# A change to a kernel

A Trainium2 kernel in raw Bass. Each change is traced through the code before it is run; then its result is given, and at the end why.

## The inputs

From the reference program:

~~~python
D_MODEL = 2048
BATCH = 1
SEQ = 512
DEPTH = 1
CHUNK = 64
N_PREV_CHUNKS = 8
BAND = N_PREV_CHUNKS + 1
REL_CLIP = 128
A_HEADS = 8
A_HEAD_DIM = 128
A_WIDTH = A_HEADS * A_HEAD_DIM
LRU_WIDTH = 512
LRU_BLOCKS = 8
LRU_BLOCK_DIM = LRU_WIDTH // LRU_BLOCKS
CONV_WIDTH = 4
LRU_C = 8.0
N_MEM = 256
C_HEADS = 4
C_HEAD_DIM = 128
C_WIDTH = C_HEADS * C_HEAD_DIM
MIX_WIDTH = A_WIDTH + LRU_WIDTH + C_WIDTH
IN_WIDTH = 3 * A_WIDTH + 2 * LRU_WIDTH + C_WIDTH
N_BRANCHES = 3
PEER_HEADS = 8
N_KEYS = 128
N_EXPERTS = N_KEYS * N_KEYS
PEER_QDIM = 256
PEER_HALF = PEER_QDIM // 2
PEER_TOPK = 16
TOK_BLOCK = 128
EPS = 1e-6
NEG = -1e30
kernel_name = "hybrid_chunk_attn_rglru_memxattn_peer"
~~~

The reference program's inputs, by name, type and shape:

~~~text
x: float32 [1, 512, 2048]
mem: float32 [1, 256, 2048]
norm1_g: float32 [2048]
w_in: float32 [2048, 4608]
attn_q_norm_g: float32 [128]
attn_k_norm_g: float32 [128]
rel_bias: float32 [8, 257]
conv_w: float32 [4, 512]
conv_b: float32 [512]
lru_wa: float32 [8, 64, 64]
lru_ba: float32 [512]
lru_wx: float32 [8, 64, 64]
lru_bx: float32 [512]
lru_lambda: float32 [512]
mem_norm_g: float32 [2048]
w_mem_kv: float32 [2048, 1024]
xq_norm_g: float32 [128]
xk_norm_g: float32 [128]
w_gate: float32 [2048, 6144]
b_gate: float32 [6144]
w_branch: float32 [2048, 2048]
w_o: float32 [2048, 2048]
norm2_g: float32 [2048]
w_peer_q: float32 [2048, 2048]
peer_keys: float32 [8, 2, 128, 128]
peer_u: float32 [16384, 2048]
peer_v: float32 [16384, 2048]
~~~

## The kernel

This version passes the check below. Parts that the changes do not touch are left out, as marked.

~~~python
from contextlib import ExitStack
import concourse.bass as bass
import numpy as np
from concourse import mybir
F32 = mybir.dt.float32
U32 = mybir.dt.uint32
F32R = mybir.dt.float32r
ALU = mybir.AluOpType
ACT = mybir.ActivationFunctionType
AX_X = mybir.AxisListType.X
P = 128
D = 2048
KC = D // P
S = 512
TT = S // P
# ... lines 16 to 18 left out
HA = 8
HC = 4
# ... lines 21 to 45 left out
SLOTS = 4
T_MK = 0
T_MV = T_MK + HC
T_LRU = T_MV + 4
# ... lines 50 to 53 left out
T_MIX = T_QC + HC + LC
# ... lines 55 to 59 left out
S_MIX = T_MIX - T_LRU
# ... lines 61 to 77 left out
A_MIX, A_WO, A_PQ = 64, 16, 16
A_ALL = A_MIX + A_WO + A_PQ
A_GATES = A_MIX - 4
A_N = 4
RINGS = 16 * (T_LRU // SLOTS)
QUIET = 10
A_SLOTS = 6
# ... lines 85 to 95 left out
NH = HA + HC
ORDER = (0, 2, 1, 3)
FILLS = 4 * (HC + LC)
def fills():
    before, behind, n = [[] for _ in range(NH)], [[] for _ in range(NH)], 2
    for h in range(NH):
# ... lines 102 to 104 left out
        for _ in range(2 if h < 6 or h == NH - 1 else 1):
# ... lines 106 to 117 left out
    def loop(self, turn, per, first=0):
# ... lines 119 to 126 left out
    def wait(self, n=None):
        n = self.start + (self.n if n is None else n)
        self.eng.wait_ge(self.sem, n if self.turn is None else self.turn * self.per + n)
def hybrid_block(nc, x_t, mem_t, g1, g2, gmem, head_g, w_memk, w_memv, w_qk, w_lru_in, w_v, rel_rev,
                 lru_w, lru_vec, w_mix, b_gate, w_o, w_pq, keys, w_exp, u_rows, v_rows, out_t):
    ctx = ExitStack()
    with ctx:
# ... lines 134 to 152 left out
        MK, MV, TZ, Z = 18448, 19472, 20496, 22544
        base = -(-nc.sbuf_base // 64) * 64
        def place(name, kib, dims, dt=F32):
            return nc.alloc_sbuf_tensor_at(name, [P, *dims], dt, offset=base + int(kib * 1024))
        xT = place("xT", 0, [KC, S])
        hT = place("hT", 32, [KC, S])
        ring = [place(f"ring{i}", 64 + 8 * i, [16, P]) for i in range(SLOTS)]
        arena = place("arena", 96, [Z + 4096])
        p_hi = place("p_hi", 80, [16, P], F32R)
        p_lo = place("p_lo", 88, [16, P], F32R)
        norm_hi = place("norm_hi", 0, [KC, S], F32R)
        norm_lo = place("norm_lo", 32, [KC, S], F32R)
        rext = place("rext", 180.0625, [EXT])[0:HA, :]
        mix_hi_b = place("mix_hi_b", 160, [KC, TM], F32R)
        mix_hi_a = place("mix_hi_a", 190.5, [KC, P], F32R)
        mix_lo = [place("mix_lo_a", 96, [HA, S], F32R), place("mix_lo_b", 152, [LC, S], F32R),
                  place("mix_lo_c", 144, [HC, S], F32R)]
        w_hi = [place(f"w_hi{i}", 80 + 16 * i, [16, P], F32R) for i in range(2)]
        w_lo = [place(f"w_lo{i}", 88 + 16 * i, [16, P], F32R) for i in range(2)]
        h_hi = place("h_hi", 32, [KC, S], F32R)
        h_lo = place("h_lo", 112, [KC, TM], F32R)
        h_tok = place("h_tok", 32, [KC, S])[:, :, TM:]
        x_tok = place("x_tok", 182, [KC, P])
        g_acc = place("g_acc", 32, [KC, S])[:, :, TM:]
        x_acc2 = place("x_acc2", 182, [KC, P])
        ohA = [place("ohA", 0, [KC, S])[:, HT * i:HT * i + HT, TM:] for i in range(2)]
        row_at = (136, 140, 190.5, 194.5)
        ohB = [place(f"ohB{i}", row_at[i], [HT, P]) for i in range(4)]
        wt = [place(f"wt{i}", (144, 164.5)[i], [NKEYS, TB]) for i in range(2)]
        act_hi = [place("act_hi", 154, [JG, ND], F32R)[:, :, :], place("act_hi2", 32, [KC, S], F32R)[:, 0:JG, 0:TM]]
        act_lo = [place("act_lo", 144, [JG, ND], F32R)[:, :, :], place("act_lo2", 32, [KC, S], F32R)[:, JG:, 0:TM]]
        act_in = [place("act_in", 144, [JG, ND])[:, :, :], place("act_in2", 32, [KC, S])[:, JG:, 0:TM]]
        wg = [place("wg", 164, [NTB, JG * TB])[:, :, :], place("wg2", 112, [NTB, JG * TB])[:, :, :]]
        whole_row = [place(f"grow{i}", (136, 190.5, 174)[i], [KC, P]) for i in range(W_BUFS)]
        grow = [whole_row[i // 2][:, 8 * (i % 2):8 * (i % 2) + 8, :].rearrange("p a n -> p (a n)") for i in range(4)]
        g_both = place("g_both", 201.75, [PAIRS, 2], U32)
        g_w = place("g_w", 202.75, [PAIRS])
        g_dot = place("g_dot", 203.25, [PAIRS])
        g_twice = place("g_twice", 203.25, [PAIRS])
        g_more = place("g_more", 203.75, [PAIRS])
        g_act = place("g_act", 203.75, [PAIRS])
        g_one = place("g_one", 201, [PAIRS], U32)
        half_rows = [w.rearrange("r (a n) -> (r a) n", a=2) for w in (u_rows, v_rows)]
        gel = [place(f"gel{i}", 198.5 + 1.25 * i, [ND]) for i in range(2)]
        rst = [place(f"rst{i}", 201 + 0.375 * i, [3, TB]) for i in range(2)]
        x_h = place("x_h", 144, [D])
        x_of = place("x_of", 180.75, [PAIRS])
        x_wof = place("x_wof", 181.25, [PAIRS])
        x_idx = place("x_idx", 190.25, [NX])
        x_w = place("x_w", 204.75, [NX])
        x_one = place("x_one", 190, [NX], U32)
        x_dot = place("x_dot", 198.5, [NX])
# ... lines 205 to 213 stand in the diff
        x2_tok = place("x2_tok", 136, [D])
        x_a = place("x_a", 190.5, [KC, P])
        h_pre = place("h_pre", 190.5, [D])
        kys_a = place("kys_a", 190.5, [2 * PH, NKEYS])
        sq_tok = place("sq_tok", 184, [S])
        q_tok = place("q_tok", 184, [S])
        q_feat = place("q_feat", 186, [4, P])
        sc_a = place("sc_a", 136, [4, 4, NKEYS])
        cand_a = place("cand_a", 188.5, [2, TOPK, TOPK])
        pick_a = place("pick_a", 190.5, [2, 2 * TOPK, TOPK])
        route_a = place("route_a", 198.5, [3, PH, TOPK])
        sv_a = place("sv_a", 200, [2, 2, TOPK])
        si_a = place("si_a", 200.25, [2, 2, TOPK], U32)
        fpos_a = place("fpos_a", 200.5, [2, TOPK], U32)
        fa_a = place("fa_a", 200.625, [2 * TOPK], U32)
        fb_a = place("fb_a", 200.75, [2 * TOPK], U32)
        fv_a = place("fv_a", 200.875, [2, TOPK])
        top_a = place("top_a", 201, [PH])
        sum_a = place("sum_a", 201.0625, [PH])
        ss_a = place("ss_a", 201.125, [4])
        root_a = place("root_a", 201.1875, [2])
        def at(offset, *dims):
            n = int(np.prod(dims))
            v = arena[:, offset:offset + n]
            if len(dims) == 1:
                return v
            names = "abcd"[:len(dims)]
            return v.rearrange(f"p ({' '.join(names)}) -> p {' '.join(names)}", **dict(zip(names[1:], dims[1:])))
        memT = at(QM, KC, MEM)
        xsq = at(KV, KC, S)
        msq = at(QC, KC, MEM)
        qT = at(QM, HA, S)
        kT = at(KV, HA, S)
        vA = at(KV + 4096, TT, HA * DH)
        qkc = at(QC, HC, S)
        gl = at(GL, LC, S)
        xl = at(XL, LC, S + TAPS - 1)
        mk = at(MK, HC, MEM)
        mv = at(MV, MT, HC * DH)
        rt = [at(Z + 1024 * i, S) for i in range(2)]
        sq = [at(Z + 1024 * i + 512, S) for i in range(2)]
        lw = at(TZ, 2, LC, P)
        xc = at(KV + 4096, LC, S)
        rg = at(KV + 6144, LC, S)
        ig = at(XL, LC, S)
        la = at(Z + 2048, LC, S)
        lr = at(TZ + 1536, S)
        fill_sq = [place(f"fill_sq{i}", 199.0625 + 2 * i, [S]) for i in range(2)]
        tb = at(TZ, HA, 2 * P)
        s_at = [P * q * (q + 1) // 2 for q in range(TT + 1)]
        s_sb = [at(Z + s_at[TT] * e, s_at[TT]) for e in range(2)]
        pT = [at(Z + 2 * s_at[TT] + (0, 512, 896, 1152)[kt], (TT - kt) * P) for kt in range(TT)]
# ... lines 266 to 278 left out
        qp = at(GL, SLOTS, S)
        sc = at(XL, SLOTS, TG, NKEYS)
# ... lines 281 to 301 left out
        x_dram = nc.dram_tensor("x_tokens", [NX, D], F32).ap()
        x2_dram = nc.dram_tensor("x2_tokens", [P, D], F32).ap()
        gel_dram = nc.dram_tensor("gelus", [NKEYS, P, ND], F32).ap()
        slot_in = [sem(f"slot_in{i}") for i in range(SLOTS)]
# ... lines 306 to 315 left out
        quarter_hi, quarter_lo = sem("quarter_hi"), sem("quarter_lo")
# ... lines 317 to 328 left out
        class Attention:
            def __init__(self, n):
                self.staged_q = sem(f"{n}_staged_q")
                self.staged_v = sem(f"{n}_staged_v")
                self.scores = sem(f"{n}_scores")
                self.taken = sem(f"{n}_taken")
# ... lines 335 to 341 left out
        heads = Attention("heads")
# ... lines 343 to 372 left out
        a_high, a_low, a_done = sem("a_high"), sem("a_low"), sem("a_done")
        a_in = slot_in + [sem(f"a_in{i}") for i in range(SLOTS, A_SLOTS)]
        a_branch = sem("a_branch")
        a_diag, a_bias = sem("a_diag"), sem("a_bias")
        a_turned, a_moved, a_wo, a_root, a_pre = sem("a_turned"), sem("a_moved"), sem("a_wo"), sem("a_root"), sem("a_pre")
        a_q_turned, a_q_feat, acc_in = sem("a_q_turned"), sem("a_q_feat"), sem("acc_in")
        dve_step, pool_step = sem("dve_step"), sem("pool_step")
        def band_s(e, q):
            return s_sb[e][:, s_at[q]:s_at[q + 1]]
        def cross_s(e, q):
            return s_sb[e][:, MEM * q:MEM * (q + 1)]
        def head_place(t, k):
            return arena[:, bass.ds((4 * t + k) * S + (t // 4) * (QC - 2 * HA * S), S)]
        def landed(eng, tile):
            eng.wait_ge(slot_in[tile % SLOTS], 16 * (tile // SLOTS + 1))
        block = ctx.enter_context(nc.Block())
        @block.sync
        def _(sync):
            def load(tile, src):
                if tile >= SLOTS:
                    sync.wait_ge(tile_done, tile - SLOTS + 1)
                slot = ring[tile % SLOTS][:, :, :].rearrange("p a b -> p (a b)")
                sync.dma_start(slot, src).then_inc(slot_in[tile % SLOTS], 16)
            def row(w, n):
                return w[bass.ds(n, 1)].rearrange("a p n -> p (a n)")
            for q in range(4):
                sync.dma_start(memT[:, 4 * q:4 * q + 4, :], mem_t[:, 4 * q:4 * q + 4, :]).then_inc(mem_in[q], 16)
            load(0, w_memk[0])
            for q in range(4):
                if q == 2:
                    load(T_MK + 1, w_memk[1])
                sync.dma_start(xT[:, 4 * q:4 * q + 4, :], x_t[:, 4 * q:4 * q + 4, :]).then_inc(x_in[q], 16)
            for k in range(2, HC):
                load(T_MK + k, w_memk[k])
            for k in range(4):
                load(T_MV + k, w_memv[k])
            sync.wait_ge(zeroed, 2)
            for side in range(2):
                for half in range(2):
                    sl = slice(64 * half, 64 * half + 64)
                    sync.dma_start(lw[sl, side, :, sl], lru_w[side, half]).then_inc(lw_in, 16)
            def load_half(slot, src):
                sync.dma_start(ring[slot][:, :, :].rearrange("p a b -> p (a b)"), src).then_inc(pair_in[slot], 16)
            for k in range(2):
                sync.wait_ge(tile_done, T_MV + k + 1)
                load_half(k, w_lru_in[k])
            def load_pairs(w, split, first, turns):
                with sync.Fori(0, turns) as t:
                    for k in range(2):
                        sync.wait_ge(quarter_lo, 8 * t + 4 * (split + k + 1))
                        load_half(k, row(w, 2 * t + first + k))
            load_pairs(w_lru_in, 0, 2, LC // 2 - 1)
            load_pairs(w_qk, S_QK - 2, 0, N_QK // 2)
            load_pairs(w_v, S_V - 2, 0, 4)
# ... lines 427 to 458 stand in the diff
                load_half(k, w_o[k])
            sync.wait_ge(tile_done, T_WO - 1)
            for q in range(4):
                sync.dma_start(xT[:, 4 * q:4 * q + 4, 0:TM], x_t[:, 4 * q:4 * q + 4, 0:TM]).then_inc(x_in[q], 16)
            load_pairs(w_o, S_WO, 2, KC // 2 - 1)
            for m_slot in range(2):
                sync.wait_ge(quarter_lo, 4 * (S_WO + KC - 1 + m_slot))
                sync.dma_start(ring[m_slot][:, :, :].rearrange("p a b -> p (a b)"), w_pq[m_slot]).then_inc(raw_in[m_slot], 16)
            def load_tile(n, src, slot, number=None):
                sync.wait_ge(split_lo, n - 1 if number is None else number)
                sync.dma_start(ring[slot][:, :, :].rearrange("p a b -> p (a b)"), src).then_inc(raw_in[slot], 16)
            def load_expert(n, slot):
                e, first_v = n - E_R, n - R_TAIL
                if n < R_V:
                    at_row = 2 * JG * (e // JG) + e % JG
                elif n < R_TAIL:
                    at_row = 2 * JG * LAG + n - R_V
                else:
                    at_row = 2 * JG * (first_v // JG) + JG + first_v % JG
                load_tile(n, w_exp[at_row], slot, parts_split(n - 2))
            def store_gelu(e, b):
                sync.wait_ge(u_gelu, e + 1)
                sync.dma_start(gel_dram[bass.ds(e, 1)].rearrange("a p n -> p (a n)"), gel[b][:, :]).then_inc(gel_out[b], 16)
            def query_loads(t, first, last):
                for k in range(6):
                    if k == 0 and not first:
                        store_gelu(2 * t - 1, 1)
                    if k == 3:
                        store_gelu(2 * t, 0)
                    n, slot = 6 * t + k + 3, (k + 3) % 2
                    if k < 2:
                        load_tile(n, row(w_pq, 4 * t + k + 2), slot)
                    elif k == 2:
                        load_tile(n, row(w_exp, 2 * t + 1), slot)
                    elif last:
                        load_expert(n, slot)
                    elif k < 5:
                        load_tile(n, row(w_pq, 4 * t + k + 1), slot)
                    else:
                        load_tile(n, row(w_exp, 2 * t + 2), slot)
            load_tile(2, w_exp[0], 0)
            query_loads(0, True, False)
            with sync.Fori(1, PH // 2 - 1) as t:
                query_loads(t, False, False)
            query_loads(PH // 2 - 1, False, True)
            def store_and_load(n, b):
                store_gelu(n - E_R - 1, (b + 1) % 2)
                load_expert(n + 3, (b + 1) % 2)
            for j in range(N_U1):
                store_and_load(R_U1 + j, j % 2)
            def store_table(block, b):
                sync.wait_ge(tab_copied, min(8 * block + 8, TAB_PARTS))
                sync.dma_start(table_dram[bass.ds(block, 1)].rearrange("a p n -> p (a n)"),
# ... lines 512 to 520 left out
            def load_weights(g, a, pieces=range(W_PIECES)):
                blocks = NTB // W_PIECES
                for p in pieces:
                    of = slice(blocks * p, blocks * (p + 1))
# ... lines 525 to 581 left out
        def _(pool):
# ... lines 583 to 590 left out
            def low_part(slot, number):
                for q in range(4):
                    part = slice(4 * q, 4 * q + 4)
                    pool.wait_ge(quarter_hi, 4 * number + q + 1)
                    nc.gpsimd.tensor_tensor(p_lo[:, part, :], ring[slot][:, part, :], p_hi[:, part, :].bitcast(F32),
                                            ALU.subtract).then_inc(quarter_lo, 1)
# ... lines 597 to 606 left out
            def v_stage(h):
                if h < HA:
                    nc.gpsimd.tensor_copy(vs[h % 2], vA[:, :, h * DH:(h + 1) * DH]).then_inc(heads.staged_v, 1)
                else:
                    j = h - HA
                    nc.gpsimd.tensor_copy(vs[h % 2][:, 0:MT, :], mv[:, :, j * DH:(j + 1) * DH]).then_inc(heads.staged_v, 1)
            def fill_low(i):
                number, q = S_QC + 1 + i // 4, i % 4
                if number == S_MIX:
                    return
                part = slice(4 * q, 4 * q + 4)
                pool.wait_ge(quarter_hi, 4 * number + q + 1)
                nc.gpsimd.tensor_tensor(p_lo[:, part, :], ring[number % 2][:, part, :], p_hi[:, part, :].bitcast(F32),
                                        ALU.subtract).then_inc(quarter_lo, 1)
# ... lines 621 to 631 left out
            pool.wait_ge(heads.scores, TT)
            q_stage(2)
            fill_low(1)
            for h in range(NH):
                for i in FILL_BEHIND[h]:
                    fill_low(i)
                if h + 3 < NH:
                    if h + 1 < HA:
                        pool.wait_ge(heads.scores, TT * (h + 2))
                    else:
                        pool.wait_ge(heads.scores, TT * HA + TT * (h + 2 - HA))
                    q_stage(h + 3)
                if h + 2 < NH:
# ... lines 645 to 649 left out
                if h + 1 < NH:
# ... lines 651 to 664 left out
            for a in range(A_ALL):
                pool.wait_ge(a_high, 2 * a + 2)
                i = 3 * (a // 16) + (a % 16 - 6) // 4 + 2
                if a < A_MIX and a % 16 in (6, 10, 14) and i < 12:
                    bias_diagonal(i)
            def low_quarters(m):
                number = S_MIX + m
                pool.wait_ge(quarter_lo, 4 * number)
                for q in range(4):
                    part = slice(4 * q, 4 * q + 4)
                    pool.wait_ge(quarter_hi, 4 * number + q + 1)
                    nc.gpsimd.tensor_tensor(p_lo[:, part, :], ring[number % 2][:, part, :], p_hi[:, part, :].bitcast(F32),
                                            ALU.subtract).then_inc(quarter_lo, 1)
# ... lines 678 to 688 left out
            def low(n, b):
                pool.wait_ge(split_hi, n + 1)
                nc.gpsimd.tensor_tensor(w_lo[b][:, :, :], ring[b][:, :, :], w_hi[b][:, :, :].bitcast(F32),
# ... lines 692 to 694 left out
            for q in range(4):
                part = slice(4 * q, 4 * q + 4)
                nc.gpsimd.tensor_tensor(w_lo[0][:, part, :], ring[1][:, part, :], w_hi[0][:, part, :].bitcast(F32), ALU.subtract
                                        ).then_inc(second_lo if q < 3 else split_lo, 1)
            pool.wait_ge(third_hi, 1)
            nc.gpsimd.tensor_tensor(w_lo[0][:, 0:4, :], ring[0][:, 0:4, :], w_hi[0][:, 0:4, :].bitcast(F32), ALU.subtract
# ... lines 701 to 710 left out
            for k in range(NS):
                part, of = slice(NX * k, NX * k + NX), slice(NX * k, NX * k + NX)
# ... lines 713 to 737 left out
        def _(act_e):
# ... lines 739 to 741 left out
            for dst, src in ((vecs[:, 0:KC], g1), (vecs[:, KC:2 * KC], g2),
                             (hgain[:, :], head_g), (bgate[:, :], b_gate), (lvec[:, :, :], lru_vec)):
                act_e.dma_start(dst, src).then_inc(vec_in, 16)
# ... lines 745 to 752 left out
            for m in range(MT):
                ins = f(root[:, m:m + 1], bank[6 + m][:, 0:1], ACT.Sqrt, scale=1.0 / D, bias=eps[:, 0:1])
# ... lines 755 to 762 left out
            for k in range(HC):
# ... lines 764 to 773 left out
                if k == 1:
                    act_e.wait_ge(norm_ss, 3)
                    f(rtx, bank[6][:, :], ACT.Sqrt, scale=1.0 / D, bias=eps[:, 0:1]).then_inc(norm_rt, 1)
# ... lines 777 to 782 left out
            def high_part(slot, number, tiles, used, quarters=range(4)):
                act_e.wait_ge(pair_in[slot], 16 * tiles)
                for q in quarters:
# ... lines 786 to 789 left out
                    part = slice(4 * q, 4 * q + 4)
                    f(p_hi[:, part, :], ring[slot][:, part, :]).then_inc(quarter_hi, 1)
            act_e.wait_ge(tile_done, T_MV + 3)
            act_e.wait_ge(pair_in[0], 16)
            for q in range(4):
                f(p_hi[:, 4 * q:4 * q + 4, :], ring[0][:, 4 * q:4 * q + 4, :]).then_inc(quarter_hi, 1)
# ... lines 796 to 840 left out
            act_e.wait_ge(rel_moved, 32)
            act_e.dma_start(tb, bass.AP(rel_dram, P - 1, [[HA * EXT - 1, P], [EXT, HA], [1, 2 * P]])).then_inc(rel_moved, 16)
            for half in range(2):
                for n in range(3):
                    two_ahead(T_V + 4 * half + n)
                act_e.wait_ge(tile_done, T_V + 4 * half + 4)
                for m in range(TT):
                    f(vA[:, m, 512 * half:512 * half + 512], bank[4 * half + m][:, :]).then_inc(v_copied, 1)
                if half == 0:
                    two_ahead(T_V + 3)
            def exps(h):
                e = h % 2
                for i in range(TT):
                    if h < HA:
                        q = ORDER[i]
                        act_e.wait_ge(heads.shifted, TT * h + i + 1)
                        f(band_s(e, q), band_s(e, q), ACT.Exp, bias=nmax[:, e, q:q + 1],
                          accum_out=ssum[:, e, q:q + 1]).then_inc(heads.exped, 1)
                    else:
                        act_e.wait_ge(heads.shifted, TT * HA + TT * (h - HA) + (i + 1 if i < 2 else TT))
                        f(cross_s(e, i), cross_ps[i], ACT.Exp, bias=nmax[:, e, i:i + 1], scale=SCALE,
                          accum_out=ssum[:, e, i:i + 1]).then_inc(heads.exped, 1)
            def copies(h):
                if h <= HA:
                    act_e.wait_ge(heads.mixed, h)
                else:
                    act_e.wait_ge(heads.mixed, HA + h - HA)
                if h < HA:
                    for kt in range(TT):
                        act_e.wait_ge(heads.turned, TT * h + (TT if kt else 1))
                        f(pT[kt], t_ps[kt]).then_inc(heads.probsT, 1)
                else:
                    for kt in range(MT):
                        act_e.wait_ge(heads.turned, TT * HA + MT * (h - HA) + (MT if kt else 1))
                        f(pTc[kt], bank[4 + kt][:, :]).then_inc(heads.probsT, 1)
            def fill_high(i):
                number, k = S_QC + 1 + i // 4, i // 4
                if number < S_MIX:
                    high_part(number % 2, number, number // 2 + 1, T_LRU + number, (i % 4,))
                elif i % 4 == 3:
                    act_e.wait_ge(tile_done, T_MIX)
                if i % 4 == 3:
                    if 2 <= k < HC + 2:
                        act_e.wait_ge(qc_ok, k - 1)
                    elif k >= HC + 2:
                        act_e.wait_ge(gl_ok, k - HC - 1)
                    if k < HC:
                        f(qkc[:, k, :], fill_ps[k % 2]).then_inc(acc_copied, 1)
                        f(fill_sq[k % 2][:, :], fill_ps[k % 2], ACT.Square).then_inc(qc_sq, 1)
                    else:
                        f(fill_sq[k % 2][:, :], fill_ps[k % 2], ACT.Gelu_apprx_tanh).then_inc(gl_gelu, 1)
                if i % 4 == 2 and 1 <= k <= HC:
                    act_e.wait_ge(qc_ss, k)
# ... lines 894 to 907 stand in the diff
            for h in range(2):
                exps(h)
                fill_high(h)
            for h in range(NH):
                copies(h)
                if h == NH - 1:
                    a_high_part(0)
                for i in FILL_BEFORE[h]:
                    fill_high(i)
                if h + 2 < NH:
                    exps(h + 2)
                for i in FILL_BEHIND[h]:
                    fill_high(i)
            def four(b):
                return bank[b][:, :].rearrange("p (t j) -> p t j", t=4)
            def a_sigmoid(i):
                act_e.wait_ge(a_bias, i + 1)
                if i >= 3:
                    act_e.wait_ge(merged_ok, i // 3)
                f(sig_a[:, i % 3, :], bank[i % 3][:, :], ACT.Sigmoid).then_inc(gate_ok, 1)
            def a_merged_high(g):
                act_e.wait_ge(a_turned, g + 1)
                f(norm_hi[:, 4 * g:4 * g + 4, TM:], four((6, 7, 0, 5)[g])).then_inc(m_hi_ok, 1)
            def a_second(i):
                act_e.wait_ge(a_wo, i + 1)
                f(x2_tok[:, S * i:S * i + S], bank[1 + i][:, :]).then_inc(x2_ok, 1)
                f(sq_tok[:, :], bank[1 + i][:, :], ACT.Square, accum_out=ss_a[:, i:i + 1]).then_inc(x2_ok, 1)
            def a_queries(j):
                act_e.wait_ge(a_done, A_MIX + A_WO + 4 * j + 4)
                if j:
                    act_e.wait_ge(a_q_turned, j)
                f(q_tok[:, :], bank[1 + j % 2][:, :]).then_inc(pq_copied, 1)
            def a_queries_turned(j):
                act_e.wait_ge(a_q_turned, j + 1)
                if j:
                    act_e.wait_ge(pq_scores, j)
                f(q_feat[:, :, :], four(3)).then_inc(a_q_feat, 1)
            def a_score_copy(j):
                act_e.wait_ge(pq_scores, j + 1)
                if j == 0:
                    act_e.wait_ge(a_moved, 48)
                    act_e.wait_ge(a_pre, 2)
                f(sc_a[:, j, :, :], four(4)).then_inc(sc_copied, 1)
            def a_token_copy(g):
                act_e.wait_ge(tok_mm, g + 1)
                f(h_tok[:, 4 * g:4 * g + 4, :], four(6 + g % 2)).then_inc(tok_copied, 1)
            for a in range(A_ALL):
                if a:
                    a_high_part(a)
                if a < A_MIX + 2 and a >= 5 and (a - 2) % 4 == 3 and (a - 2) // 4 % 4 < 3:
                    a_sigmoid(3 * ((a - 2) // 16) + (a - 2) // 4 % 4)
                if a == A_GATES + 2:
                    for g in range(3):
                        a_merged_high(g)
                if a == A_MIX + 2:
                    a_merged_high(3)
                if a >= A_MIX + 5 and a <= A_MIX + 17 and (a - A_MIX - 5) % 4 == 0:
                    a_second((a - A_MIX - 5) // 4)
                if a == A_MIX + 17:
# ... lines 967 to 969 left out
                    f(root_a[:, 0:1], root_a[:, 1:2], ACT.Sqrt, scale=1.0 / D, bias=eps[:, 0:1]).then_inc(a_root, 1)
# ... lines 971 to 980 left out
            act_e.wait_ge(a_done, A_ALL)
            high_part(S_MIX % 2, S_MIX, S_MIX // 2 + 1, T_LRU + S_MIX)
# ... lines 983 to 988 left out
            act_e.wait_ge(a_low, 2 * A_ALL)
            branch_copies(0)
            def next_tile(c, b, quarters=range(4)):
                high_part((b + 1) % 2, 4 * c + S_MIX + b + 1, 2 * c + (S_MIX + b + 1) // 2 + 1, 4 * c + T_MIX + b + 1,
# ... lines 993 to 1033 left out
            f(w_hi[1][:, :, :], ring[0][:, :, :]).then_inc(split_hi, 1)
            act_e.wait_ge(raw_in[1], 16)
            act_e.wait_ge(tile_done, T_PQ)
            f(w_hi[0][:, :, :], ring[1][:, :, :]).then_inc(split_hi, 1)
            def third_high(q):
# ... lines 1039 to 1042 left out
                part = slice(4 * q, 4 * q + 4)
                f(w_hi[0][:, part, :], ring[0][:, part, :]).then_inc(third_hi if q < 3 else split_hi, 1)
            act_e.wait_ge(norm_ss, 4)
            f(root[:, 0:TG], bank[6][:, 0:TG], ACT.Sqrt, scale=1.0 / D, bias=eps[:, 0:1]).then_inc(norm_rt, 1)
# ... lines 1047 to 1055 left out
            def high_ahead(n, b):
                act_e.wait_ge(raw_in[b], n * 8 + (32 - 8 * b))
                f(w_hi[b][:, :, :], ring[b][:, :, :]).then_inc(split_hi, 1)
# ... lines 1059 to 1114 left out
            def table_block(t, b, first, parts=8):
# ... lines 1116 to 1120 left out
                elif b:
# ... lines 1122 to 1135 left out
            def high_half(n, b, half):
                part = slice(half * (KC // 2), (half + 1) * (KC // 2))
                f(w_hi[b][:, part, :], ring[b][:, part, :]).then_inc(split_hi, 1)
# ... lines 1139 to 1185 left out
        def _(dve):
# ... lines 1187 to 1294 left out
                        lru_factors(k)
                    if t == 2:
                        lru_scan(k)
            dve.wait_ge(rel_moved, 48)
            v.memset(tb[0:CHUNK, :, 2 * P - CHUNK:], NEG).then_inc(bias_ok, 1)
            dve.wait_ge(bias_ok, 1)
            def shift(e, q, row, scale, done):
                step(v.reduce_max(smax[:, e, q:q + 1], row, AX_X))
                v.tensor_scalar(nmax[:, e, q:q + 1], smax[:, e, q:q + 1], scale, None, ALU.mult).then_inc(done, 1)
            def take(h):
                e = h % 2
                if h >= HA:
                    for q in range(TT):
                        dve.wait_ge(heads.scores, TT * HA + TT * (h - HA) + (q + 1 if q < 2 else TT))
                        shift(e, q, cross_ps[q], -SCALE, heads.shifted)
                    return
                if h >= 2:
                    dve.wait_ge(heads.turned, TT * (h - 1))
                for i, q in enumerate(ORDER):
                    dve.wait_ge(heads.scores, TT * h + max(i + 1, 2))
                    near = max(q - 1, 0) * P
                    w = (q + 1) * P
                    row = band_s(e, q)
                    if near:
                        st.did(v.tensor_scalar(row[:, 0:near], band_ps[q][:, 0:near], SCALE, tb[:, h, 0:1], ALU.mult, ALU.add))
                    v.scalar_tensor_tensor(out=row[:, near:w], in0=band_ps[q][:, near:w], scalar=SCALE,
                                           in1=tb[:, h, 2 * P - (w - near):], op0=ALU.mult, op1=ALU.add
                                           ).then_inc(heads.taken, 1)
                    if near:
                        st.wait()
                    dve.wait_ge(heads.taken, TT * h + i + 1)
                    shift(e, q, row, -1.0, heads.shifted)
            def scale(h):
                e = h % 2
                for i in range(TT):
                    q = ORDER[i] if h < HA else i
                    s_q = band_s(e, q) if h < HA else cross_s(e, q)
                    dve.wait_ge(heads.exped, TT * h + i + 1)
                    step(v.reciprocal(rinv[:, e, q:q + 1], ssum[:, e, q:q + 1]))
                    v.tensor_scalar(s_q, s_q, rinv[:, e, q:q + 1], None, ALU.mult).then_inc(heads.probs, 1)
            def put(h):
                j = h if h < HA else h - HA
                dve.wait_ge(heads.mixed, h + 1)
                v.tensor_scalar((qT if h < HA else qkc)[:, j, :], bank[4][:, :], 1.0, None, ALU.mult).then_inc(heads.out, 1)
            def fill_end(i):
                k = i // 4
                if i % 4 == 2 and 1 <= k <= HC:
                    r = fill_sq[(k - 1) % 2][:, :]
                    dve.wait_ge(qc_rt, k)
                    step(v.reciprocal(r, r))
                    v.scalar_tensor_tensor(out=qkc[:, k - 1, :], in0=qkc[:, k - 1, :], scalar=hgain[:, 2:3], in1=r,
                                           op0=ALU.mult, op1=ALU.mult).then_inc(qc_ok, 1)
                if i % 4 == 3 and k >= HC:
# ... lines 1348 to 1354 stand in the diff
                    dve.wait_ge(a_high, 2 * a + half + 1)
                    v.tensor_tensor(lo[:, part], raw[:, part], hi[:, part].bitcast(F32), ALU.subtract).then_inc(a_low, 1)
            take(0)
            scale(0)
            take(1)
            for h in range(NH):
                if h + 2 < NH:
                    take(h + 2)
                if h + 1 < NH:
                    scale(h + 1)
                else:
                    a_low_part(0)
                put(h)
                for i in FILL_BEFORE[h] + FILL_BEHIND[h]:
                    fill_end(i)
            dve.wait_ge(gl_ok, LC)
            dve.wait_ge(heads.out, HA + HC)
            def a_split(a):
                for k in (2 * a, 2 * a + 1):
                    v.tensor_copy(mix_hi_a[:, k, :], branches[k][:, TM:]).then_inc(branch_high, 1)
                for k in (2 * a, 2 * a + 1):
                    dve.wait_ge(branch_high, k + 1)
                    v.tensor_tensor(branch_lo[k][:, TM:], branches[k][:, TM:], mix_hi_a[:, k, :].bitcast(F32), ALU.subtract
                                    ).then_inc(a_branch, 1)
            def a_weigh(nb, b):
                dve.wait_ge(a_done, 16 * nb + (16 if b else 15))
                dve.wait_ge(gate_ok, 3 * nb + b + 1)
                v.tensor_tensor(sig_a[:, b, :], sig_a[:, b, :], bank[3 + b][:, :], ALU.mult).then_inc(y_used, 1)
            def a_merge(nb):
                dve.wait_ge(y_used, 3 * nb + 3)
                step(v.tensor_tensor(sig_a[:, 0, :], sig_a[:, 0, :], sig_a[:, 1, :], ALU.add))
                v.tensor_tensor(m_tok[:, S * nb:S * nb + S], sig_a[:, 0, :], sig_a[:, 2, :], ALU.add).then_inc(merged_ok, 1)
            def a_merged_low(g):
                part = slice(4 * g, 4 * g + 4)
                dve.wait_ge(m_hi_ok, g + 1)
                v.tensor_tensor(norm_lo[:, part, TM:], bank[(6, 7, 0, 5)[g]][:, :].rearrange("p (t j) -> p t j", t=4),
                                norm_hi[:, part, TM:].bitcast(F32), ALU.subtract).then_inc(m_ready, 1)
            def a_norm():
                dve.wait_ge(x2_ok, 8)
                v.reduce_sum(root_a[:, 1:2], ss_a[:, :], AX_X).then_inc(a_root, 1)
                dve.wait_ge(a_root, 2)
                step(v.reciprocal(root_a[:, 0:1], root_a[:, 0:1]))
                for half in range(2):
                    part = slice(D // 2 * half, D // 2 * (half + 1))
                    v.tensor_scalar(h_pre[:, part], x2_tok[:, part], root_a[:, 0:1], None, ALU.mult).then_inc(a_pre, 1)
                for c in range(KC):
                    dve.wait_ge(h2_hi, 4 * (c // 4) + 4)
                    v.scalar_tensor_tensor(out=norm_lo[:, c, TM:], in0=bank[(5, 6, 7, 0)[c // 4]][:, (c % 4) * P:(c % 4 + 1) * P],
                                           scalar=vecs[:, KC + c:KC + c + 1], in1=norm_hi[:, c, TM:].bitcast(F32),
                                           op0=ALU.mult, op1=ALU.subtract).then_inc(h2_ready, 1)
            for a in range(A_ALL):
                if a:
                    a_low_part(a)
# ... lines 1408 to 1414 left out
                if a >= 16 and a % 16 == 0 and a <= A_MIX:
                    a_weigh(a // 16 - 1, 0)
                if a >= 16 and a % 16 == 1 and a <= A_MIX + 1:
# ... lines 1418 to 1420 left out
                if a == A_MIX + 2:
                    a_merged_low(3)
                if a == A_MIX + A_WO + 1:
                    a_norm()
            def best16(groups):
# ... lines 1426 to 1429 left out
                for half in (slice(0, 8), slice(8, 16)):
# ... lines 1431 to 1487 left out
            halves = [slice(half * (KC // 2), (half + 1) * (KC // 2)) for half in range(2)]
# ... lines 1489 to 1529 left out
            def low_quarter(m, q):
                number, part = S_MIX + m, slice(4 * q, 4 * q + 4)
                dve.wait_ge(quarter_hi, 4 * number + q + 1)
                v.tensor_tensor(p_lo[:, part, :], ring[number % 2][:, part, :], p_hi[:, part, :].bitcast(F32), ALU.subtract
                                ).then_inc(quarter_lo, 1)
# ... lines 1535 to 1566 left out
            dve.wait_ge(quarter_lo, 4 * (S_MIX + QUIET))
# ... lines 1568 to 1586 left out
            v.tensor_tensor(w_lo[1][:, :, :], ring[0][:, :, :], w_hi[1][:, :, :].bitcast(F32), ALU.subtract).then_inc(split_lo, 1)
# ... lines 1588 to 1604 left out
            for q in range(1, 4):
                part = slice(4 * q, 4 * q + 4)
# ... lines 1607 to 1611 left out
                v.tensor_tensor(w_lo[0][:, part, :], ring[0][:, part, :], w_hi[0][:, part, :].bitcast(F32), ALU.subtract
# ... lines 1613 to 1655 left out
            def low(b, number):
                dve.wait_ge(split_hi, number)
                v.tensor_tensor(w_lo[b][:, :, :], ring[b][:, :, :], w_hi[b][:, :, :].bitcast(F32), ALU.subtract
# ... lines 1659 to 1691 left out
            def low_half(b, n, half):
                part = slice(half * (KC // 2), (half + 1) * (KC // 2))
                dve.wait_ge(split_hi, parts_split(n, half))
                v.tensor_tensor(w_lo[b][:, part, :], ring[b][:, part, :], w_hi[b][:, part, :].bitcast(F32), ALU.subtract
# ... lines 1696 to 1703 left out
            def add_outputs(n, q):
                dve.wait_ge(tile_done, n + T_PQ + 1)
                two = slice(2 * q, 2 * q + 2)
# ... lines 1707 to 1814 left out
        def _(pe):
            def mm(out, lhsT, rhs, start=True, stop=True):
                return nc.tensor.matmul(out, lhsT, rhs, start=start, stop=stop)
            def project(n, out, rhs):
                landed(pe, n)
                for k in range(KC):
                    ins = mm(out, ring[n % SLOTS][:, k, :], rhs(k), start=(k == 0), stop=(k == KC - 1))
# ... lines 1822 to 1846 left out
            for c in range(KC):
                pe.wait_ge(mem_h, c + 1)
                ins = mm(bank[0][:, 0:MEM], ring[0][:, c, :], memT[:, c, :], start=(c == 0), stop=(c == KC - 1))
# ... lines 1850 to 1867 left out
            for n in range(4):
                landed(pe, T_MV + n)
                w = ring[n][:, :, :].rearrange("p (c a) b -> p c (a b)", c=4)
# ... lines 1871 to 1879 left out
            def project_split(number, out, r_hi, r_lo, between=None):
                for q in range(4):
                    pe.wait_ge(quarter_lo, 4 * number + q + 1)
# ... lines 1883 to 1920 left out
            for half in range(2):
                if half:
                    pe.wait_ge(head_rt, HC + N_QK)
                for n in range(4):
                    wh, wl = (w[:, :, :].rearrange("p (c a) b -> p c (a b)", c=4) for w in (p_hi, p_lo))
                    for c in range(4):
                        pe.wait_ge(quarter_lo, 4 * (S_V + 4 * half + n) + c + 1)
                        for m in range(TT):
                            if half == 0 and n == 0 and c == 0:
                                pe.wait_ge(head_sq, HC + N_QK - TT + m + 1)
                            tok = slice(m * P, (m + 1) * P)
# ... lines 1932 to 1936 left out
            def head_scores(h):
                if h < HA:
                    pe.wait_ge(heads.staged_q, h + 1)
                    pe.wait_ge(heads.taken, TT * h)
                    for q in ORDER:
                        mm(band_ps[q], qs[h % 2][:, q * P:(q + 1) * P], kT[:, h, 0:(q + 1) * P]).then_inc(heads.scores, 1)
                else:
                    j = h - HA
                    pe.wait_ge(heads.staged_q, HA + j + 1)
                    pe.wait_ge(heads.taken, TT * HA)
                    pe.wait_ge(heads.exped, TT * HA + TT * j)
                    for q in range(TT):
                        mm(cross_ps[q], qs[h % 2][:, q * P:(q + 1) * P], mk[:, j, :]).then_inc(heads.scores, 1)
# ... lines 1950 to 1973 left out
            def mix_head(h):
                e = h % 2
                if h < HA:
                    pe.wait_ge(heads.staged_v, h + 1)
# ... lines 1978 to 1981 left out
                else:
                    j = h - HA
                    pe.wait_ge(heads.staged_v, HA + j + 1)
# ... lines 1985 to 1988 left out
            def fill(i):
# ... lines 1990 to 1992 left out
                elif q == 0 and k >= HC + 2:
                    pe.wait_ge(gl_gelu, k - HC - 1)
                pe.wait_ge(quarter_lo, 4 * (S_QC + k) + q + 1)
# ... lines 1996 to 2008 left out
            for h in range(NH):
# ... lines 2010 to 2012 left out
                if h + 2 < NH:
# ... lines 2014 to 2017 left out
            def a_part(a, to, of_hi, of_lo, closes=True):
                for c in range(8):
                    if c % 4 == 0:
                        pe.wait_ge(a_low, 2 * a + c // 4 + 1)
                    k = 8 * (a % 2) + c
                    out, first, last = to(k)
                    ins = split_mm(out[:, 2 * P * (a // 2 % 2):2 * P * (a // 2 % 2 + 1)], of_hi(k), of_lo(k),
                                   a_hi[a % 2][:, c, :], a_lo[a % 2][:, c, :], k == first, closes and k == last)
# ... lines 2026 to 2053 left out
            def a_turn(src, g, to):
                for t in range(4):
                    ins = nc.tensor.transpose(bank[to][:, P * t:P * t + P], src[:, S * g + P * t:S * g + P * t + P], ident[:, :])
# ... lines 2057 to 2090 left out
            for i in range(4):
                pe.wait_ge(*((gate_ok, 11), (gate_ok, 12), (y_used, 10), (y_used, 11))[i])
                for n in range(4):
# ... lines 2094 to 2097 left out
                    a_part(A_MIX + 4 * i + n, whole(1 + i), a_norm_hi, a_norm_lo, closes=False)
# ... lines 2099 to 2106 left out
            for j in range(4):
                if j >= 2:
                    pe.wait_ge(pq_copied, j - 1)
                for kq in range(4):
                    if j == 0:
                        pe.wait_ge(h2_ready, KC if kq else 8)
                    a_part(A_MIX + A_WO + 4 * j + kq, whole(1 + j % 2), a_norm_hi, a_norm_lo)
# ... lines 2114 to 2119 left out
            def b_gate(c, b, between=None):
                project_split(4 * c + S_MIX + b, bank[b][:, 0:TM], norm_hi[:, :, 0:TM], norm_lo[:, :, 0:TM], between)
            def b_branches(c):
                first = (0, HA, HA + LC, KC)
                for n in range(KC):
                    if n % 4 == 0:
                        pe.wait_ge(quarter_lo, 16 * c + 4 * (S_MIX + 3) + n // 4 + 1)
# ... lines 2127 to 2150 left out
            for q in range(4):
                pe.wait_ge(quarter_lo, 4 * S_WO + q + 1)
# ... lines 2153 to 2171 left out
            def scores(n, k):
# ... lines 2173 to 2177 left out
            def query(t, k, n, b, first, pair=False):
                pe.wait_ge(split_lo, n + 1)
                for c in range(KC):
                    ins = split_mm(bank[k % 2][:, 0:TM], w_hi[b][:, c, :], w_lo[b][:, c, :], h_hi[:, c, 0:TM], h_lo[:, c, :],
                                   c == 0, c == KC - 1)
                    if c == KC // 2 - 1 and k % 2:
                        if not pair:
                            pe.wait_ge(sc_copied, 4 * t + k + A_N - 4)
                        scores(4 * t + k - 1, k - 1)
# ... lines 2187 to 2201 left out
            def last_scores(t, k, first):
                if not first:
                    pe.wait_ge(sc_copied, 4 * t + k + A_N - 3)
                scores(4 * t + k, k)
# ... lines 2206 to 2229 left out
            for part in range(4):
                if part == 0:
                    pe.wait_ge(second_lo, 4)
                elif part < 3:
# ... lines 2234 to 2237 left out
                if part in (1, 2):
                    scores(part - 1, part - 1)
# ... lines 2240 to 2297 left out
            def v_products(g, a, n0):
                for c in range(KC):
# ... lines 2300 to 2309 left out
                    elif c > 1:
# ... lines 2311 to 2343 left out
def layout(a):
# ... lines 2345 to 2350 left out
    mix = np.stack([*(stationary(a["w_gate"][:, b * D:(b + 1) * D]) for b in range(3)), stationary(a["w_branch"])], axis=1)
# ... lines 2352 to 2354 left out
    return {
# ... lines 2356 to 2364 left out
        "w_o": stationary(a["w_o"]), "w_pq": stationary(a["w_peer_q"]),
# ... lines 2366 to 2369 left out
def kernel(**inputs):
# ... lines 2371 to 2379 left out
    return np.ascontiguousarray(o.transpose(2, 1, 0).reshape(1, S, D))
~~~

## The check

Each version is built for the chip and then run in the instruction-level simulator with its race detector on. The run must end, and the outputs must be finite and agree with the reference within bounds. A version can fail by a data race, a semaphore race, a deadlock, NaN or inf, wrong values, a read of memory that it has not written, or a refusal by the build. The simulator fills memory that was never written with NaN and refuses most reads of bytes that still belong to an earlier tile.

## Change 1, to the kernel above

~~~diff
--- before.py
+++ after.py
@@ -205,9 +205,9 @@
         x_act = place("x_act", 198.75, [NX])
         x_sel = place("x_sel", 204.5, [NX])
         ident_r = place("ident_r", 204.75, [P], F32R)
-        a_raw = [ring[0][:, :, :], ring[1][:, :, :]] + [place(f"a_raw{kib}", kib, [16, P])[:, :, :] for kib in (128, 176, 160, 168)]
+        a_raw = [place(f"a_raw{kib}", kib, [2, KC, P])[:, :, :, :] for kib in (120, 64, 160)]
         a_hi = [place("a_hi", 112, [8, 2 * P], F32R), place("a_hi_p", 80, [8, 2 * P], F32R)]
-        a_lo = [place("a_lo", 120, [8, 2 * P], F32R), place("a_lo_p", 88, [8, 2 * P], F32R)]
+        a_lo = [place("a_lo", 176, [8, 2 * P], F32R), place("a_lo_p", 88, [8, 2 * P], F32R)]
         sig_a = place("sig_a", 184, [3, S])
         bias_d = [place(f"bias_d{i}", 198.5 + 2 * i, [4, P]) for i in range(2)]
         m_tok = place("m_tok", 136, [D])
@@ -427,32 +427,30 @@
             load_pairs(w_qk, S_QC - 2, N_QK, HC // 2)
             load_pairs(w_lru_in, S_QC + HC - 2, LC, LC // 2)
             mix_of = w_mix.rearrange("(c f) p n -> c f p n", f=4)
-            def quarter_of(a):
-                i, first, part = a // 4, a // 2 % 2 * 2, slice(D // 2 * (a % 2), D // 2 * (a % 2 + 1))
+            def tile_of(a):
+                i, n = a // 4, a % 4
                 if a < A_MIX:
-                    at_tile = 4 * (i // 4) + first
-                    src = mix_of[at_tile:at_tile + 2, i % 4, :, part]
-                else:
-                    w, i = (w_o, i - A_MIX // 4) if a < A_MIX + A_WO else (w_pq, i - (A_MIX + A_WO) // 4)
-                    src = w[4 * i + first:4 * i + first + 2, :, part]
-                return src.rearrange("t p n -> p t n")
+                    return mix_of[4 * (i // 4) + n, i % 4, :, :]
+                if a < A_MIX + A_WO:
+                    return w_o[a - A_MIX]
+                return w_pq[a - A_MIX - A_WO]
             for a in range(A_ALL):
-                if a < 2:
-                    sync.wait_ge(quarter_lo, 4 * (S_MIX - 1 + a))
-                elif a == 2:
+                if a == 0:
+                    sync.wait_ge(heads.scores, TT * HA)
+                elif a == 1:
                     sync.wait_ge(heads.staged_v, HA)
-                elif a == 3:
-                    sync.wait_ge(heads.taken, TT * HA)
+                elif a < 4:
+                    sync.wait_ge(quarter_lo, 4 * (S_MIX - 3 + a))
                 elif a < A_SLOTS:
                     sync.wait_ge(heads.mixed, NH)
                 else:
-                    sync.wait_ge(a_low, 2 * (a - A_SLOTS + 1))
-                sync.dma_start(a_raw[a % A_SLOTS].rearrange("p (t c) j -> p t (c j)", t=2), quarter_of(a)
+                    sync.wait_ge(a_low, 4 * (a // 2 - 2))
+                sync.dma_start(a_raw[a // 2 % 3][:, a % 2].rearrange("p c j -> p (c j)"), tile_of(a)
                                ).then_inc(a_in[a % A_SLOTS], 16)
                 if a == A_MIX + 3:
                     sync.wait_ge(a_done, A_MIX)
                     sync.dma_start(x_a[:, :, :], x_t[:, :, TM:]).then_inc(a_moved, 16)
-            sync.wait_ge(a_low, 2 * (A_ALL - 1))
+            sync.wait_ge(a_low, 2 * (A_ALL - 2))
             load_pairs(w_mix, S_MIX - 2, 0, 2 * KC)
             for k in range(2):
                 sync.wait_ge(quarter_lo, 4 * (S_WO - 1 + k))
@@ -894,14 +892,16 @@
                     f(fill_sq[(k - 1) % 2][:, :], fill_ps[(k - 1) % 2], ACT.Sqrt, scale=1.0 / DH,
                       bias=eps[:, 0:1]).then_inc(qc_rt, 1)
             def a_high_part(a):
-                act_e.wait_ge(a_in[a % A_SLOTS], (RINGS if a % A_SLOTS < SLOTS else 0) + 16 * (a // A_SLOTS + 1))
+                if a % 2 == 0:
+                    for i in (a, a + 1):
+                        act_e.wait_ge(a_in[i % A_SLOTS], (RINGS if i % A_SLOTS < SLOTS else 0) + 16 * (i // A_SLOTS + 1))
                 if a == 0:
                     act_e.wait_ge(heads.scores, TT * HA)
                 elif a == 1:
                     act_e.wait_ge(tile_done, T_MIX)
                 else:
                     act_e.wait_ge(a_done, a - 1)
-                src = a_raw[a % A_SLOTS].rearrange("p (t c) j -> p c t j", t=2)
+                src = a_raw[a // 2 % 3].rearrange("p t c j -> p c t j")[:, 8 * (a % 2):8 * (a % 2) + 8]
                 for half in range(2):
                     part = slice(4 * half, 4 * half + 4)
                     f(a_hi[a % 2][:, part, :].rearrange("p c (t j) -> p c t j", t=2), src[:, part]).then_inc(a_high, 1)
@@ -1348,7 +1348,9 @@
                     dve.wait_ge(gl_gelu, k - HC + 1)
                     v.tensor_tensor(gl[:, k - HC, :], gl[:, k - HC, :], fill_sq[k % 2][:, :], ALU.mult).then_inc(gl_ok, 1)
             def a_low_part(a):
-                raw = a_raw[a % A_SLOTS].rearrange("p (t c) j -> p c t j", t=2)
+                raw = a_raw[a // 2 % 3].rearrange("p t c j -> p c t j")[:, 8 * (a % 2):8 * (a % 2) + 8]
+                if a == 0:
+                    dve.wait_ge(heads.taken, TT * HA)
                 hi, lo = (w[a % 2][:, :, :].rearrange("p c (t j) -> p c t j", t=2) for w in (a_hi, a_lo))
                 for half in range(2):
                     part = slice(4 * half, 4 * half + 4)
~~~

### Trace

1. Hunks in order.
 - `a_raw`: six 8 KiB slots become three 16 KiB slots at 120, 64 and 160 KiB. `a_lo[0]` moves from 120 to 176 KiB. `a_hi` (112), `a_hi_p` (80) and `a_lo_p` (88) stay.
 - Sync: `quarter_of` becomes `tile_of`, one whole tile per DMA. The start waits, the reuse wait and the final wait before `load_pairs(w_mix, ...)` change.
 - `a_high_part`: waits on two `a_in` at even `a`; the source view changes.
 - `a_low_part`: the same view, plus a wait on `heads.taken` at `a == 0`.

2. Shapes and indices. `[2, KC, P]` is 2·16·128·4 = 16384 bytes, so the slots are 120..136, 64..80 and 160..176. `a_lo[0]` is 8·256·4 = 8 KiB, 176..184, and `sig_a` starts at 184. Nothing in this set overlaps.
 For a=0: i=0, n=0, tile `mix_of[0, 0]`. For a=1: `mix_of[1, 0]`. For a=2,3: tiles 2 and 3 of slot 64. PE writes columns `2 * P * (a // 2 % 2)` with k = `8 * (a % 2) + c`, so pair 0 must supply tiles 0,1 and pair 1 tiles 2,3, which it does. The view `p c t j` sliced `8 * (a % 2)` gives chunks 0..7 for a=0 and 8..15 for a=1. At a=64 it reads `w_o[0]`; at a=95, `w_pq[15]`. The old formula `4 * i + first` names the same tiles. Values agree.

3. Operand legality. The ACT source is 128 partitions with free dims 4, 2, 128 and steps 128, 2048, 1; the old one had the same rank with step 1024 for `t`. The DMA destination is a contiguous 2048-word row per partition from an HBM row of 2048. This closes.

4. Is a slot reused too early? Reuse wait `4 * (a // 2 - 2)`: a=6 waits 4, which is both halves of a=0 and 1, the readers of pair 0. a=50 waits 92 = 2·46; pair 25 reuses pair 22 (a=44,45), the last of the 46 parts. a=95 waits 180 = 2·90; pair 47 reuses pair 44 (a=88,89). Each `a_low` follows its `a_high`, so ACT's read is covered too.
 After the loop, `a_low` ≥ 188 covers parts 0..93. Slot 64..80 last holds pair 46 (a=92,93), so the ring is free for `load_pairs(w_mix, ...)`.

5. Do counts on `a_in` mix? For a=6, `a_in[0]` goes from RINGS+16 to RINGS+32, issued after `a_low` 4, hence after ACT's waits for a=0 and a=1. The odd part needs no wait of its own because the even one waited for both. For a=94: RINGS does not apply to index 4, and it waits 16·16 on `a_in[4]`, then 16·16 on `a_in[5]` for a=95. That is 16 trips for each index, since 96/6 = 16. No deadlock appears: three pairs may be in flight and consuming pair p never needs pair p+3.

6. First DMAs. a=0 writes 120..128. With the arena at 96, the old `a_hi` at 112 guarded by `heads.scores` fits `kT` at 112..128, though `KV` is left out. `heads.scores` = TT·HA = 32 comes from the last band matmul, which reads `kT`. a=1 writes 128..136, in `vA`; `heads.staged_v` ≥ 8 follows Pool's last `vA` read. a=2 and a=3 wait 4·(S_MIX−1) and 4·S_MIX for rings 0 and 1, the same waits those bytes had as a=0 and 1. a=4,5 wait `heads.mixed` ≥ NH, which covers 160..176. These close.

7. What lay at 176..184 when `a_lo[0]` is first written? `TZ` = 20496 words = 80.0625 KiB, so `tb` is 176.0625..184.0625. DVE reads `tb` in `take(h)`; the added `dve.wait_ge(heads.taken, TT * HA)` covers the last reads, and `st.wait()` the `near` reads.
 But 176..176.0625 is below `tb`. `MV` = 19472 words; `mv` is MT·HC·DH = 1024 words, ending at 20496. So the last 64 bytes of `mv` (row m=1, columns 496..511) are the first 16 words of `a_lo[0]`.

8. Who reads those 64 bytes last? Pool: `nc.gpsimd.tensor_copy(vs[h % 2][:, 0:MT, :], mv[:, :, j * DH:(j + 1) * DH])` with h=11, j=3, which reads columns 384..511. It raises `heads.staged_v` to 12.
 The first write is `a_low_part(0)`, half 0, which covers words 0..1023. It is issued on DVE at h=11, before `put(11)`.

9. Does anything order the two? DVE waits `heads.taken` 32, `a_high` 1 and, from `put(10)`, `heads.mixed` 11. Head 10's mix needs `staged_v` 11, not 12. `a_high` 1 comes from ACT after `copies(11)`, which waits `heads.mixed` 11 and head 11's `heads.turned`; head 11's mix consumes the copies and comes later. The DMAs for a=0 and 1 wait only `heads.scores` 32 and `staged_v` 8. None of these is `staged_v` 12 or `mixed` 12.

10. Could `quarter_lo` order it by Pool's program order? Sync's preceding `load_pairs` reaches quarter_lo 4·(S_QC+HC+2) = 4·(S_MIX−2), Pool's `fill_low(23)`. PE's fills at head 10 need `fill_low(i - 4)`, with i near 28, so about 24 or 25. `v_stage(11)` reuses `vs[1]` and must follow head 9's mix, so it falls near Pool's h=9 trip, where fills are near 26. The exact lists in lines 102 to 117 and the Pool lines 645 to 664 are left out, so this part is an estimate.
 Before the change, the DMA into 176..184 was a=3 and followed a=1's `quarter_lo` 4·S_MIX, hence `fill_low(27)`. The new write no longer depends on that wait: it sits on a=3, whose data `a_low_part(0)` does not need.

11. Do the engines order it themselves? The Trainium skill's architecture page says engines run in parallel and synchronize only through semaphores. A Pool read and a DVE write of the same SBUF bytes therefore need one, and the added wait names only `tb`'s reader.

12. End of life at 176..184. `mix_hi_b` (160..184) is written by `branch_copies` on ACT after `act_e.wait_ge(a_done, A_ALL)`, so PE has finished with `a_lo`. For a ≥ 2, `a_low_part` follows `a_high_part`, which waits `a_done` a−1, so the buffer of a−2 is free. Both close.

13. Weighing: indices, counts, slot reuse and the closing waits hold. The one open access is `a_lo[0]` over the last 64 bytes of `mv`, with no printed wait connecting Pool's copy for head 11 to DVE's first low part. Left-out Pool lines could still order it by an earlier increment. The forecast is a data race between those two accesses.

Verdict before the run: it fails with a data race (chance of passing: 33 in 100).

### Result

The version failed with a data race.

~~~text
RaceCondition: Single-core race (core 0)
WRITE(a_lo_121) without proper synchronization with prior op READ(arena_55) which is Pool instruction #177, but this WRITE is only synchronized with Pool instructions through #175.
Prior Instruction I-1448 :  PL TensorCopy wait:S[heads_mixed]>=10 out=[dt.float32@arena_55_set+17920:[[26640, 128], [1, 256]]] in=[dt.float32@arena_55_set+19856:[[26640, 128], [512, 2], [1, 128]]]  update:S[heads_staged_v]++1
Current Instruction I-8294 : DVE TensorTensor wait:S[a_high]>=1 out=[dt.float32r@a_lo_121_set:[[2048, 128], [1, 1024]]] in=[dt.float32@a_raw120_116_set:[[4096, 128], [128, 4], [2048, 2], [1, 128]], dt.float32@a_hi_119_set:[[2048, 128], [1, 1024]]] op=AluOpType.subtract  update:S[a_low]++1
~~~

## Trying a fix

Steps 7 to 9 found it. READ(arena_55), Pool #177, is `v_stage(11)`: it reads words 19856 on with `heads_mixed` >= 10 and raises `heads_staged_v`. The WRITE(a_lo_121) is synchronized only through #175. DVE needs `heads.staged_v` at NH before its first low part.

~~~diff
--- before.py
+++ after.py
@@ -1352,4 +1352,5 @@
                 if a == 0:
                     dve.wait_ge(heads.taken, TT * HA)
+                    dve.wait_ge(heads.staged_v, NH)
                 hi, lo = (w[a % 2][:, :, :].rearrange("p c (t j) -> p c t j", t=2) for w in (a_hi, a_lo))
                 for half in range(2):
~~~

`v_stage` raises `heads.staged_v` once per head, so NH is reached only when the copy for head 11 has finished, and both halves of `a_low_part(0)` follow it. That copy waits for `heads.mixed` 10 and needs nothing from `put(11)`, so a deadlock is unlikely. Slots, counts and space stay as they were. The remaining risk is a second race over the moved slots that this one hid, perhaps against a left-out line. Chance of passing: 87 in 100.

The patched version passed the check.

The pass confirms that Pool's copy was the missing order and that the wait deadlocks nothing; the patched version was not run on a chip. It cures the fault and keeps change 1 whole. DVE's first low part can no longer run ahead of that copy. `put(11)` waits for `heads.mixed` 12, and head 11's mix waits for `heads.staged_v` 12, so it came after the copy without the patch. The moved slots and start waits were tested only together, so no hunk is proven alone.

## Why change 1 failed

The deciding rule is in the Trainium skill's architecture page: engines run in parallel and synchronize only through semaphores. Before change 1, the DMA of a = 3 was the first to write over the last 64 bytes of `mv`, after sync had waited `quarter_lo` 4·S_MIX for a = 1. That wait likely came after the Pool copy; the Pool lines that would show it are left out. A chip could give head 11 wrong `mv` values (not run).

The trace in hindsight. The forecast was right, and by the real cause. Steps 7 to 9 decided it.

Step 10 has one false number: "= 4·(S_MIX−2), Pool's `fill_low(23)`". That count finishes tile S_MIX−3 = S_QC+5, which is i // 4 = 4, so the last part is `fill_low(19)`. Its `fill_low(27)` for 4·S_MIX is right.

The rest of step 10, on where `v_stage(11)` falls among the fills, was a guess over left-out lines. The failing run settled the doubt that step 13 kept open: no left-out wait ordered the two accesses. The patched version adds only that order and passes. Step 12 also rested on the left-out body of `branch_copies`.

To carry over. When a buffer moves to a new offset, add up in bytes every older buffer that touches its range, including the last few bytes of a neighbour, and check that the last old reads and writes of those bytes are complete before the new first write, through a wait of its own engine, a chain of waits or an explicit drain that covers their completion.
